# A change to a kernel

A Trainium2 kernel in Tile. Each change is traced through the code before it is run; then its result is given, and at the end why.

## The inputs

From the reference program:

~~~python
D_MODEL = 1024
BATCH = 1
SEQ = 512
DEPTH = 1
MEM_LEN = 256
EPS = 1e-6
BRANCH_WIDTH = 512
N_BRANCH = 3
A_WIDTH = BRANCH_WIDTH
A_HEADS = 8
A_HEAD_DIM = A_WIDTH // A_HEADS
A_CONV = 4
RG_C = 8.0
B_HEADS = 4
B_DK = BRANCH_WIDTH // B_HEADS
B_DV = BRANCH_WIDTH // B_HEADS
B_CONV = 4
B_CHUNK = 64
C_WIDTH = BRANCH_WIDTH
C_GROUP = 16
C_GROUPS = C_WIDTH // C_GROUP
C_STATE = 64
X_HEADS = 4
X_HEAD_DIM = D_MODEL // X_HEADS
D_FF = 3 * D_MODEL
FFN_CONV = 3
IN_SPLITS = (A_WIDTH, A_WIDTH,
             B_HEADS * B_DK, B_HEADS * B_DK,
             B_HEADS * B_DV, B_HEADS * B_DV,
             B_HEADS, B_HEADS,
             C_WIDTH,
             N_BRANCH * D_MODEL)
D_IN = sum(IN_SPLITS)
kernel_name = "hybrid_rglru_deltanet_s5_block"
~~~

The reference program's inputs, by name, type and shape:

~~~text
x: float32 [1, 512, 1024]
mem: float32 [1, 256, 1024]
mix_norm: float32 [1, 1024]
w_in: float32 [1, 1024, 6664]
b_gate: float32 [1, 3072]
a_conv_w: float32 [1, 4, 512]
a_conv_b: float32 [1, 512]
a_w_r: float32 [1, 8, 64, 64]
a_b_r: float32 [1, 512]
a_w_i: float32 [1, 8, 64, 64]
a_b_i: float32 [1, 512]
a_lam: float32 [1, 512]
b_conv_w: float32 [1, 4, 1536]
b_a_log: float32 [1, 4]
b_dt_bias: float32 [1, 4]
b_norm: float32 [1, 128]
c_lam_re: float32 [1, 32, 64]
c_lam_im: float32 [1, 32, 64]
c_log_dt: float32 [1, 32]
c_b_re: float32 [1, 32, 64, 16]
c_b_im: float32 [1, 32, 64, 16]
c_c_re: float32 [1, 32, 16, 64]
c_c_im: float32 [1, 32, 16, 64]
c_d: float32 [1, 512]
c_glu_w: float32 [1, 512, 512]
c_glu_b: float32 [1, 512]
w_branch: float32 [1, 3, 512, 1024]
w_out: float32 [1, 1024, 1024]
xa_norm: float32 [1, 1024]
mem_norm: float32 [1, 1024]
xa_w_q: float32 [1, 1024, 1024]
xa_w_kv: float32 [1, 1024, 2048]
xa_w_o: float32 [1, 1024, 1024]
ffn_norm: float32 [1, 1024]
ffn_w_up: float32 [1, 1024, 6144]
ffn_conv_w: float32 [1, 3, 6144]
ffn_conv_b: float32 [1, 6144]
ffn_w_down: float32 [1, 3072, 1024]
final_norm: float32 [1024]
~~~

## The kernel

This version passes the check below. Parts that the changes do not touch are left out, as marked.

~~~python
from contextlib import ExitStack
import numpy as np
import concourse.bass as bass
import concourse.tile as tile
from concourse import mybir
F32 = mybir.dt.float32
F32R = mybir.dt.float32r
AF = mybir.ActivationFunctionType
ALU = mybir.AluOpType
AX = mybir.AxisListType
EPS = 1e-6
GA_N = (2, 2, 0)
CH = 1.14
LV = 0.91
XW = 30.0
VW = 10.0
GW = 20.0
SPD = 30.0
NW = 20.0
MY = 8.0
RW = 9.69
IY = 1.6
VY = 2.41
RY = 2.6
M0 = 2.86
HY = 2.79
HRW = 4.0
TY = 2.4
NS, NP, WB = 18, 2, 3
WARM = 4
XA, GA, Q_, K_, V_, Z_ = 0, 4, 8, 12, 16, 20
def weight_order():
    o = [("uc", t) for t in range(4)]
    for b in (K_, Q_, V_):
        o += [("in", b + t) for t in range(4)]
        if b == Q_:
            o.insert(-3, ("ba",))
    for t in range(4):
        o += [("in", XA + t), ("in", GA + t)]
        if t == 1:
            o += [("in", Z_ + t) for t in range(4)]
    for br in (0, 2, 1):
        gt = lambda mp: [("gate", br * 8 + 2 * mp), ("gate", br * 8 + 2 * mp + 1)]
        ahead = GA_N[br]
        first = [k for mp in range(ahead) for k in gt(mp)]
        if br == 1:
            o += [("wk", m) for m in range(8)]
            o += [("wv", c, kp) for c in range(2) for kp in range(4)]
        o += first
        if br == 2:
            o += [("glu", 0), ("glu", 1)]
        for mp in range(4):
            o += (gt(mp) if mp >= ahead else []) + [("br", br, mp)]
    o += [("out", m) for m in range(8)]
    o += [("wq", m) for m in range(8)]
    o += [("wo", m) for m in range(8)]
    for half in range(2):
        for i in range(12 * half, 12 * half + 12):
            o += [("up", i), ("up", 24 + i)]
        if half == 0:
            o += [("down", mp, t) for mp in range(4) for t in range(3)]
        else:
            o += [("dn9", t) for t in range(9)] + [("dn3", t) for t in range(3)]
    return o
ORDER = weight_order()
class Layout:
    def __init__(self, items):
        self.off = {}
        n = 0
        for name, w in items:
            self.off[name] = (n, w)
            n += w
        self.n = n
PAR = Layout([
    ("g_mix", 8), ("g_xa", 8), ("g_mem", 8), ("g_ffn", 8), ("g_fin", 8),
    ("b_gate", 24), ("a_cw", 16), ("a_cb", 4), ("a_br", 4), ("a_bi", 4), ("a_lam", 4),
    ("b_cw", 48), ("b_alog", 4), ("b_dtb", 4), ("b_norm", 1),
    ("c_d", 4), ("glu_b", 4), ("f_cw", 144), ("f_cb", 48),
    ("lam_re", 32), ("lam_im", 32), ("log_dt", 32),
])
CST = Layout([("ident", 128), ("ones", 128), ("triu", 128), ("pm", 128), ("nm", 128),
              ("q32", 64)])
class Kern:
    def __init__(self, ctx, tc, ap):
        self.tc, self.nc, self.ap = tc, tc.nc, ap
        self.sd = tc.nc.sync
        p = lambda name, bufs=1, **k: ctx.enter_context(tc.tile_pool(name=name, bufs=bufs, **k))
        self.cpool = p("const")
        self.raw = p("raw", 3)
        self.whi = p("whi", WB)
        self.wlo = p("wlo", WB)
        self.slots = p("slots", NS)
        self.tmp = p("tmp", 10)
        self.small = p("small", 2)
        self.ps = p("psm", 4, space=bass.MemoryType.PSUM)
        self.pd = p("psd", 4, space=bass.MemoryType.PSUM)
        self.dr = p("dram", 1, space=bass.MemoryType.DRAM)
        self.wi = 0
        self.dma_i = 0
        self.split_i = 0
        self.rawt, self.wt = {}, {}
        self.gens = []
    def slot(self, name, dt=F32):
        return self.slots.tile([128, 2048], dt, tag="slot", name=name)
    def t512(self, name, dt=F32):
        return self.tmp.tile([128, 512], dt, tag="t", name=name)
    def psm(self, name):
        return self.ps.tile([128, 512], F32, tag="m", name=name)
    def psd(self, name):
        return self.pd.tile([128, 512], F32, tag="d", name=name)
    def par(self, name):
        o, w = PAR.off[name]
        return self.P[:, o:o + w]
    def cst(self, name):
        o, w = CST.off[name]
        return self.C[:, o:o + w]
    def act(self, out, in_, func=AF.Copy, **k):
        return self.nc.scalar.activation(out=out, in_=in_, func=func, **k)
    def tt(self, out, a, b, op, eng=None):
        return (eng or self.nc.vector).tensor_tensor(out=out, in0=a, in1=b, op=op)
    def ts(self, out, a, s1, s2=None, op0=ALU.mult, op1=None, eng=None):
        e = eng or self.nc.vector
        if op1 is None:
            return e.tensor_scalar(out=out, in0=a, scalar1=s1, scalar2=None, op0=op0)
        return e.tensor_scalar(out=out, in0=a, scalar1=s1, scalar2=s2, op0=op0, op1=op1)
    def stt(self, out, a, s, b, op0, op1):
        return self.nc.vector.scalar_tensor_tensor(out=out, in0=a, scalar=s, in1=b, op0=op0, op1=op1)
    def mm(self, out, lhsT, rhs, start, stop):
        return self.nc.tensor.matmul(out, lhsT=lhsT, rhs=rhs, start=start, stop=stop)
    def tr(self, out, in_):
        return self.nc.tensor.transpose(out, in_, self.cst("ident"))
    def start(self, g):
        e = [g, 0.0]
        self.gens.append(e)
        return e
    def pump(self, us):
        for e in list(self.gens):
            e[1] -= us
            while e[1] <= 0:
                try:
                    e[1] += next(e[0]) or 2.6
                except StopIteration:
                    self.gens.remove(e)
                    break
    def drain(self, e):
        while e in self.gens:
            self.pump(1.3)
    def mms(self, ps, ws, xs, first=True, last=True, pump=True):
        nk = len(ws)
        us = 0.216 * ps.shape[-1] / 512
        acc = 0.0
        for k in range(nk):
            for q, (l, r) in enumerate(self.passes(ws[k], xs[k])):
                self.mm(ps, l, r, first and k == 0 and q == 0, last and k == nk - 1 and q == 2)
            acc += 3 * us
            if pump and acc > 1.2:
                self.pump(acc)
                acc = 0.0
        if pump and acc:
            self.pump(acc)
    def mms3(self, ps, w, e, x, first, last):
        p = self.passes([z[:, e * 128:(e + 1) * 128] for z in w], x)
        for q, (l, r) in enumerate(p):
            self.mm(ps, l, r, first and q == 0, last and q == 2)
    def w_dma(self, upto):
        while self.dma_i < min(upto, len(ORDER)):
            i = self.dma_i
            t = self.raw.tile([128, 1024], F32, tag="raw", name=f"raw{i}")
            self.nc.sync.dma_start(out=t, in_=self.ap["wts"][i])
            self.rawt[i] = t
            self.dma_i += 1
    def w_split(self, upto):
        while self.split_i < min(upto, len(ORDER)):
            i = self.split_i
            self.w_dma(i + 1)
            r = self.rawt.pop(i)
            h = self.whi.tile([128, 1024], F32R, tag="hi", name=f"whi{i}")
            l = self.wlo.tile([128, 1024], F32R, tag="lo", name=f"wlo{i}")
            self.act(h, r)
            self.tt(l, r, h, ALU.subtract)
            self.wt[i] = (h, l)
            self.split_i += 1
    def wnext(self, key, ahead=WB - 1):
        i = self.wi
        assert ORDER[i] == key, (ORDER[i], key)
        self.wi += 1
        self.w_split(i + 1 + ahead)
        self.w_dma(self.split_i + 1)
        return self.wt.pop(i)
    @staticmethod
    def passes(w, x):
        (wh, wl), (xh, xl) = w, x
        return [(wh, xh), (wh, xl), (wl, xh)]
    def group(self, keys, xs, n=512, late=1, pump=True, kouter=False):
        nk = len(xs)
        out = []
        ws = [self.wnext(k, ahead=max(0, WB - len(keys))) for k in keys] if len(keys) > 1 else None
        pss = [self.psm(f"ps_{keys[0][0]}") for _ in keys]
        segs = [range(0, nk - late), range(nk - late, nk)] if len(keys) > 1 else [range(nk)]
        if kouter:
            segs = [range(k, k + 1) for k in range(nk)]
        for seg in segs:
            for j, key in enumerate(keys):
                w = ws[j] if ws else self.wnext(key)
                self.mms(pss[j][:, :n], [[t[:, k * 128:(k + 1) * 128] for t in w] for k in seg],
                         [xs[k] for k in seg], seg[0] == 0, seg[-1] == nk - 1, pump)
        return pss
    def split(self, hi, lo, src, scale=1.0):
        if isinstance(scale, float) and scale == 1.0:
            ins = self.act(hi, src)
            self.tt(lo, src, hi, ALU.subtract)
        else:
            ins = self.act(hi, src, scale=scale)
            self.stt(lo, src, scale, hi, ALU.mult, ALU.subtract)
        return ins
    def kx(self, name):
        t = [self.slot(f"{name}{i}") for i in range(2)]
        self.xs = t
        return [t[k // 4][:, (k % 4) * 512:(k % 4 + 1) * 512] for k in range(8)]
    def kslots(self, name, nk=8, n=512, dt=F32R):
        per = 2048 // n
        hs = [self.slot(f"{name}h{i}", dt) for i in range((nk + per - 1) // per)]
        ls = [self.slot(f"{name}l{i}", dt) for i in range((nk + per - 1) // per)]
        v = lambda s, k: s[k // per][:, (k % per) * n:(k % per + 1) * n]
        return [(v(hs, k), v(ls, k)) for k in range(nk)]
    def sumsq(self, acc, k, x, nk, n=512, apart=0, eng=None, pin=False):
        s = acc if k == 0 else self.t512("sq")[:, :n]
        ins = self.act(s, x, AF.Square)
        if pin:
            self.pin(ins)
        if k > 0 and k < nk - apart:
            self.tt(acc, acc, s, ALU.add, eng)
        return s
    def rstd(self, parts, n=512, bc=True, name="r", copy=True, pin=False):
        nt = n // 128
        ps = self.psd("ssp")
        for i, a in enumerate(parts):
            for t in range(nt):
                self.mm(ps[:, t:t + 1], a[:, t * 128:(t + 1) * 128], self.cst("ones")[:, 0:1],
                        i == 0 and t == 0, i == len(parts) - 1 and t == nt - 1)
        rt = self.small.tile([128, 4], F32, tag="rt", name="rt")
        self.act(rt[:, :nt], ps[:, :nt], AF.Sqrt, scale=1.0 / 1024, bias=self.eps)
        ins = self.nc.vector.reciprocal(out=rt[:, :nt], in_=rt[:, :nt])
        if pin:
            self.tc.keep_in_program_order(ins)
        if not bc:
            return rt, None
        return rt, self.bcast_rows(rt[:, :nt], name, copy)
    def bcast_rows(self, rt, name, copy=True):
        nt = rt.shape[1]
        dg = self.t512("diag")
        dv = dg[:, :nt * 128].rearrange("p (t c) -> p t c", t=nt)
        self.tt(dv, self.cst("ident").unsqueeze(1).to_broadcast([128, nt, 128]),
                rt.unsqueeze(2).to_broadcast([128, nt, 128]), ALU.mult)
        ps = self.psd("rbp")
        self.mm(ps[:, :nt * 128], self.cst("ones"), dg[:, :nt * 128], True, True)
        if not copy:
            return ps[:, :nt * 128]
        rb = self.small.tile([128, 512], F32, tag="rb", name="rb", bufs=1)
        self.act(rb[:, :nt * 128], ps[:, :nt * 128])
        return rb
    def run(self):
        nc = self.nc
        cp = self.cpool
        self.P = cp.tile([128, PAR.n], F32, name="par")
        self.C = cp.tile([128, CST.n], F32, name="cst")
        x = self.kx("x")
        self.eps = cp.tile([128, 1], F32, name="eps")
        xin = self.ap["xT"]
        w01 = [self.raw.tile([128, 1024], F32, tag="raw", name=f"raw{i}") for i in range(2)]
        nc.sync.dma_start(out=x[0], in_=xin[:, 0])
        nc.scalar.dma_start(out=self.P, in_=self.ap["par"])
        for k in (1, 3):
            nc.scalar.dma_start(out=x[k], in_=xin[:, k])
        for k in range(0, 8, 2):
            if k:
                nc.sync.dma_start(out=x[k], in_=xin[:, k])
            c = slice(k * 128, k * 128 + 256)
            for i in range(2):
                nc.sync.dma_start(out=w01[i][:, c], in_=self.ap["wts"][i, :, c])
            if k > 2:
                nc.sync.dma_start(out=x[k + 1], in_=xin[:, k + 1])
        self.dma_i = 2
        nc.sync.dma_start(out=self.C, in_=self.ap["cst"])
        z = self.t512("z")
        nc.vector.memset(z, 0.0)
        self.act(z[:, 511:], z[:, 510:511])
        ps = self.psd("warm")
        for i in range(WARM):
            self.mm(ps[:, :256], z[:, :128], z[:, :256], True, True)
        nc.vector.memset(self.eps, EPS)
        self.pads = []
        for i in range(NP):
            t = cp.tile([128, 515], F32, name=f"pad{i}")
            nc.vector.memset(t[:, 0:3], 0.0)
            self.pads.append(t)
        self.padi = 0
        par5 = self.s5_params()
        next(par5)
        xg = self.kslots("xg")
        acc = self.t512("acc")
        hl = [(self.whi.tile([128, 1024], F32R, tag="hi", name=f"whi{i}"),
               self.wlo.tile([128, 1024], F32R, tag="lo", name=f"wlo{i}")) for i in range(2)]
        for k in range(8):
            self.pin(self.split(*xg[k], x[k], self.par("g_mix")[:, k:k + 1]))
            if k % 2 == 0:
                c = slice(k * 128, k * 128 + 256)
                for i in range(2):
                    self.pin(self.split(hl[i][0][:, c], hl[i][1][:, c], w01[i][:, c]))
        self.wt = {0: hl[0], 1: hl[1]}
        self.split_i = 2
        for k in range(3):
            self.sumsq(acc, k, x[k], 8, pin=k == 0)
        pss = self.group([("uc", 0), ("uc", 1)], xg, kouter=True, pump=False)
        for k in range(3, 8):
            self.sumsq(acc, k, x[k], 8, pin=k == 3)
        pss += self.group([("uc", 2)], xg, pump=False)
        rt, rb = self.rstd([acc])
        self.mixer(x, xg, rb, pss, par5)
    def conv(self, ps, taps, nt, bias, out, rb=None):
        t = self.pads[self.padi % NP]
        self.padi += 1
        if rb is None:
            self.act(t[:, 3:], ps)
        else:
            self.tt(t[:, 3:], ps, rb, ALU.mult)
        if bias is None:
            self.act(out, t[:, 3:], AF.Copy, scale=taps[:, nt - 1:nt])
        else:
            self.act(out, t[:, 3:], AF.Identity, scale=taps[:, nt - 1:nt], bias=bias)
        for j in range(nt - 1):
            o = 3 - (nt - 1) + j
            self.stt(out, t[:, o:o + 512], taps[:, j:j + 1], out, ALU.mult, ALU.add)
    def mixer(self, x, xg, rb, pss, par5):
        nc = self.nc
        cp = self.cpool
        bcw = self.par("b_cw")
        self.sub_done = self.dgates_done = self.s5_done = self.br0_done = self.z_done = False
        self.mg = None
        self.uperm = self.slot("uperm")
        def s5_delta():
            yield from par5
            yield from self.s5()
            self.s5_done = True
        self.start(s5_delta())
        for i in range(4):
            ps = pss[i] if i < 3 else self.group([("uc", i)], xg)[0]
            nrj = lambda a: a.rearrange("p (n r j) -> p n r j", r=2, j=4)
            self.tt(self.uperm[:, i * 512:(i + 1) * 512].rearrange("p (j r n) -> p n r j", r=2, j=4), nrj(ps), nrj(rb), ALU.mult)
        h = self.kslots("h")
        for k in range(8):
            tk = self.t512("ht")
            self.stt(tk, x[k], self.par("g_mix")[:, k:k + 1], rb, ALU.mult, ALU.mult)
            self.split(*h[k], tk)
        self.kraw, self.qraw, self.vraw = self.slot("kraw"), self.slot("qraw"), self.slot("vraw")
        def qkv_evac(ps, t, rb=None):
            dst, h = {K_: self.kraw, Q_: self.qraw, V_: self.vraw}[t // 4 * 4], t % 4
            a = self.t512("cv")
            w = t - Q_
            self.conv(ps, bcw[:, w * 4:w * 4 + 4], 4, None, a, rb)
            self.act(dst[:, h * 512:(h + 1) * 512], a, AF.Silu)
        for t in list(range(K_, K_ + 4)) + list(range(Q_, Q_ + 4)) + list(range(V_, V_ + 4)):
            early = K_ <= t < K_ + 3
            ps = self.group([("in", t)], xg if early else h)[0]
            qkv_evac(ps, t, rb if early else None)
            if t == K_ + 3:
                self.wg = [cp.tile([128, 256], F32, name=f"wg{i}") for i in range(2)]
                for i in range(2):
                    self.wg_dma(i)
            if t == Q_:
                wh, wl = self.wnext(("ba",))
                w3, l3 = (z.rearrange("p (k c) -> p k c", k=8) for z in (wh, wl))
                self.act(w3[:, :, 8:16], l3[:, :, 8:16])
                pb = self.psd("pba")
                for k in range(8):
                    for q in range(2):
                        self.mm(pb[:16], w3[:, k, :16], h[k][q], k == 0 and q == 0, k == 7 and q == 1)
                    self.pump(0.43)
                bt = self.t512("bt")[0:16]
                self.act(bt, pb[0:16])
                pt = self.psd("pbt")
                for c in range(4):
                    self.nc.tensor.transpose(pt[:, c * 16:c * 16 + 16], bt[:, c * 128:(c + 1) * 128], self.cst("ident")[0:16, 0:16])
                self.ba = cp.tile([128, 4, 8], F32, name="ba")
                p3 = pt[:, :64].rearrange("p (c s j) -> p c s j", c=4, s=2)
                self.act(self.ba, p3[:, :, 0])
                self.tt(self.ba, self.ba, p3[:, :, 1], ALU.add)
                self.start(self.delta_gates())
        side = self.start(self.delta())
        self.ya = self.kslots("ya", 4)
        xfga = self.slot("xfga")
        rgs = []
        for i in range(4):
            ps = self.group([("in", XA + i)], h)[0]
            if i >= 2:
                self.drain(rgs[i - 2])
            xf, ga = (xfga[:, (2 * (i % 2) + z) * 512:(2 * (i % 2) + z + 1) * 512] for z in range(2))
            self.conv(ps, self.par("a_cw")[:, i * 4:i * 4 + 4], 4, self.par("a_cb")[:, i:i + 1], xf)
            ps = self.group([("in", GA + i)], h)[0]
            self.act(ga, ps, AF.Gelu_apprx_tanh)
            rgs.append(self.start(self.rglru(i, xf, ga)))
            if i == 1:
                self.z = self.slot("z")
                for j in range(4):
                    ps = self.group([("in", Z_ + j)], h)[0]
                    self.act(self.z[:, j * 512:(j + 1) * 512], ps, AF.Silu)
                self.z_done = True
        hbg = cp.tile([128, 24], F32, name="hbg")
        self.gs(hbg, self.par("b_gate"), 0.5)
        macc = [self.slot("macc0"), self.slot("macc1")]
        mv = lambda m: macc[m // 4][:, (m % 4) * 512:(m % 4 + 1) * 512]
        tga = self.slot("tga")
        def gates(br, mp):
            tg = []
            for j in range(2):
                m = 2 * mp + j
                ps = self.group([("gate", br * 8 + m)], h)[0]
                u = tga[:, m * 512:(m + 1) * 512] if br == 0 and m < 4 else self.t512("gu")
                self.act(u, ps, AF.Tanh, scale=0.5, bias=hbg[:, br * 8 + m:br * 8 + m + 1])
                tg.append(u)
            return tg
        for br in (0, 2, 1):
            tgs = [gates(br, mp) for mp in range(GA_N[br])] if br != 1 else []
            if br == 0:
                for g in rgs:
                    self.drain(g)
                y = self.ya
            elif br == 2:
                while not self.s5_done:
                    self.pump(1.3)
                self.glu()
                self.br0_done = True
                mem = self.start(self.mem_prep())
                y = self.yc
            else:
                while self.mg is None:
                    self.pump(1.3)
                self.mem_keys(mem)
                self.mem_values()
                tgs = [gates(br, mp) for mp in range(GA_N[1])]
                self.drain(side)
                y = self.yb
                msp = self.kslots("msp")
            for mp in range(4):
                tg = tgs[mp] if mp < len(tgs) else gates(br, mp)
                w = self.wnext(("br", br, mp))
                for j in range(2):
                    m = 2 * mp + j
                    ps = self.psm("psb")
                    self.mms(ps, [[t[:, (j * 4 + k) * 128:(j * 4 + k + 1) * 128] for t in w] for k in range(4)], y)
                    if br == 0:
                        self.stt(mv(m), tg[j], 1.0, ps, ALU.add, ALU.mult)
                    else:
                        t = self.t512("pr")
                        self.stt(t, tg[j], 1.0, ps, ALU.add, ALU.mult)
                        self.stt(mv(m), t, 0.5 if br == 2 else 1.0, mv(m), ALU.mult, ALU.add)
                    if br == 1:
                        self.split(*msp[m], mv(m))
        self.x = self.kx("x1")
        self.residual("out", msp, 0.5, "g_xa", first=True)
        self.attention()
    def residual(self, key, xs, scale, gname, first=False):
        acc = self.t512("acc2")
        xg = None
        groups = [[0, 1]] + [[m] for m in range(2, 8)]
        for g in groups:
            pss = self.group([(key, m) for m in g], xs, pump=False)
            for m, ps in zip(g, pss):
                if first:
                    x0 = self.t512("x0")
                    self.nc.sync.dma_start(out=x0, in_=self.ap["xT"][:, m])
                else:
                    x0 = self.x[m]
                self.stt(self.x[m], ps, scale, x0, ALU.mult, ALU.add)
                if xg is None:
                    xg = self.kslots("xg")
                self.split(*xg[m], self.x[m], self.par(gname)[:, m:m + 1])
                self.sumsq(acc, m, self.x[m], 8)
        self.xg, self.acc = xg, acc
    def delta(self):
        nc = self.nc
        sm = lambda name, w, dt=F32: self.cpool.tile([128, w], dt, name=name)
        hv = lambda t, h: t[:, h * 512:(h + 1) * 512]
        un = lambda t, h, n: t[:, h * 512 + n * 128:h * 512 + n * 128 + 128]
        u4 = lambda t: t.rearrange("p (n c) -> p n c", n=4)
        vtok = self.vraw
        ss = sm("ss", 32)
        for ti, (src, dst) in enumerate(((self.kraw, None), (self.qraw, None), (self.vraw, vtok))):
            for h in range(4):
                ps = self.psd("trp")
                for n in range(4):
                    self.tr(ps[:, n * 128:(n + 1) * 128], un(src, h, n))
                yield 0.5
                if ti < 2:
                    jk = self.t512("junk")
                    for n in range(4):
                        c = slice(n * 128, (n + 1) * 128)
                        self.act(jk[:, c], ps[:, c], AF.Square,
                                 accum_out=ss[:, ti * 16 + h * 4 + n:ti * 16 + h * 4 + n + 1])
                if ti == 2:
                    self.act(hv(dst, h), ps)
        rk, rq, nrk, br, nbr = (sm(n, 16) for n in ("rk", "rq", "nrk", "bvr", "nbr"))
        self.act(ss, ss, AF.Sqrt, bias=self.eps)
        nc.vector.reciprocal(out=ss, in_=ss)
        rk = ss[:, 0:16]
        self.ts(rq, ss[:, 16:32], 128 ** -0.5)
        self.ts(nrk, rk, -1.0)
        while not self.dgates_done:
            yield
        beta, g, gc = self.dg
        self.tt(br, beta, rk, ALU.mult)
        self.tt(nbr, br, nrk, ALU.mult)
        while not self.s5_done:
            yield
        ktok = self.slot("ktok")
        keT, qeT, kdec = self.kraw, self.qraw, ktok
        nA, qk = self.slot("nA"), self.slot("qk")
        Rl, gt, kd = sm("Rl", 16), sm("gt", 16), sm("kd", 16)
        Rs = self.slot("R")
        self.sd.dma_start(out=Rs, in_=self.gcd.rearrange("u c -> (u c)").partition_broadcast(128))
        yield RW
        for h in range(4):
            pt = self.psd("trk")
            for n in range(4):
                self.tr(pt[:, n * 128:(n + 1) * 128], un(self.kraw, h, n))
            R = E = hv(Rs, h)
            D, DT = self.t512("D"), self.t512("DT")
            gcb = gc[:, h * 4:h * 4 + 4].unsqueeze(2).to_broadcast([128, 4, 128])
            self.tt(u4(DT), u4(R), gcb, ALU.subtract)
            self.tt(u4(D), u4(DT), self.cst("pm").unsqueeze(1).to_broadcast([128, 4, 128]), ALU.add)
            self.tt(u4(DT), u4(DT), self.cst("nm").unsqueeze(1).to_broadcast([128, 4, 128]), ALU.add)
            self.act(Rl[:, h * 4:h * 4 + 4], R[:, 127::128])
            self.act(E, R, AF.Exp)
            self.act(D, D, AF.Exp, scale=-1.0)
            self.act(DT, DT, AF.Exp)
            pk, pq = self.psd("pk"), self.psd("pq")
            for n in range(4):
                c = slice(n * 128, (n + 1) * 128)
                self.mm(pk[:, c], un(self.kraw, h, n), un(self.kraw, h, n), True, True)
                self.mm(pq[:, c], un(self.kraw, h, n), un(self.qraw, h, n), True, True)
            yield 0.5
            for n in range(4):
# ... lines 543 to 551 left out
        dA = self.dr.tile([16, 4, 32, 32], F32, name="dA")
        dX = self.dr.tile([2, 16, 4, 32, 16], F32, name="dX")
# ... lines 554 to 580 left out
        X = self.slot("X")
# ... lines 582 to 587 left out
        Z = self.Zi = self.slot("Zi")
# ... lines 589 to 596 left out
        for gi in range(2):
# ... lines 598 to 603 left out
            Q = self.t512("Qt")
# ... lines 605 to 623 left out
        for gi in range(2):
# ... lines 625 to 629 left out
            Q = self.t512("Qt")
# ... lines 631 to 644 left out
        S = None
        vt = lambda n: vtok.rearrange("p (h n c) -> p h n c", h=4, n=4)[:, :, n, :]
        for n in range(4):
# ... lines 648 to 670 left out
            for h in range(4):
                c = slice(h * 128, (h + 1) * 128)
                if S is not None:
                    self.mm(po[:, c], un(qeT, h, n), S[:, c], True, False)
                self.mm(po[:, c], un(qk, h, n), vn[:, c], S is None, True)
            yield CH
            if n < 3:
# ... lines 678 to 684 left out
                S = Sn
# ... lines 686 to 693 left out
        self.tt(o3, o3, rqn, ALU.mult)
        self.act(oss, oss, AF.Sqrt, scale=1.0 / 128, bias=self.eps)
        nc.vector.reciprocal(out=oss, in_=oss)
        self.tt(o3, o3, rqn, ALU.mult)
# ... lines 698 to 713 left out
    def gt(self, out, a, b, op):
        return self.pin(self.nc.gpsimd.tensor_tensor(out=out, in0=a, in1=b, op=op))
    def gs(self, out, a, s1, s2=None, op0=ALU.mult, op1=None):
        return self.pin(self.ts(out, a, s1, s2, op0, op1, eng=self.nc.gpsimd))
    def gz(self, out, v=0.0):
        return self.pin(self.nc.gpsimd.memset(out, v))
    def pin(self, ins):
        self.tc.keep_in_program_order(ins)
        return ins
    def exp(self, out, x, k, r, e):
        M = 12582912.0
# ... lines 725 to 740 left out
    def delta_gates(self):
        sm = lambda name, w: self.cpool.tile([128, w], F32, name=name)
# ... lines 743 to 745 left out
        bv = lambda t: t.rearrange("p (h n) -> p h n", h=4)
        self.act(bv(beta), ba[:, :, 0:4].rearrange("p c h -> p h c"), AF.Tanh, scale=0.5)
        self.gs(xs[:, 16:20], self.par("a_lam"), -1.0)
        self.gs(t[:, 20:24], self.par("b_alog"), 1.0)
# ... lines 750 to 758 left out
        yield SPD
        self.pin(self.nc.vector.reciprocal(out=s, in_=s))
        self.gt(s, s, t[:, w], ALU.mult)
        self.gt(s2, s, s, ALU.mult)
# ... lines 763 to 787 left out
        self.gcd = self.dr.tile([16, 128], F32, name="gcd")
# ... lines 789 to 791 left out
    def wg_dma(self, i):
        self.sd.dma_start(out=self.wg[i % 2], in_=self.ap["wrg"][i])
    def rglru(self, i, xf, ga):
# ... lines 795 to 804 left out
        t, u, a, b = (self.t512(f"rg{q}") for q in range(4))
        self.act(t, pr, AF.Tanh, scale=0.5, bias=self.hbr[:, c])
        self.act(b, pi, AF.Tanh, scale=0.5, bias=self.hbi[:, c])
        self.act(a, t, AF.Exp, scale=self.n4[:, c], bias=self.n4[:, c])
        self.act(u, t, AF.Tanh, scale=self.s4[:, c], bias=self.s4[:, c])
        self.act(t, a, AF.Square)
        self.stt(b, b, 1.0, xf, ALU.add, ALU.mult)
        yield 2.6
        self.stt(u, t, 1.0, u, ALU.add, ALU.mult)
        self.act(u, u, AF.Sqrt, scale=0.25)
        nc.vector.memset(u[:, 0:1], 0.5)
        yield 2.6
# ... lines 817 to 821 left out
    def s5_params(self):
# ... lines 823 to 825 left out
        def sm(w):
            o = _o[0]
            _o[0] += w
            assert _o[0] <= 2048
            return s5p[:, o:o + w]
        self.s5P = self.cpool.tile([128, 304], F32, name="s5P")
        self.BC = self.slot("BC")
        lr, li, ld = self.par("lam_re"), self.par("lam_im"), self.par("log_dt")
        W = 32
# ... lines 835 to 840 left out
        M = 12582912.0
# ... lines 842 to 851 left out
        yield 0
        self.sd.dma_start(out=self.BC, in_=self.ap["bc"])
        self.pin(self.act(tnh, x, AF.Tanh, scale=0.5))
        self.pin(self.act(sn, r, AF.Sin))
        self.pin(self.act(hs, r, AF.Sin, scale=0.5))
        gt(hs, hs, hs, ALU.mult)
        gs(hs, hs, 2.0)
# ... lines 859 to 863 left out
        AR, AI = sm(5 * W), sm(5 * W)
# ... lines 865 to 870 left out
        def cmul(outr, outi, xr, xi, yr, yi, n):
            v = lambda t: t[:, :n * W].rearrange("p (t g) -> p t g", t=n)
            b = lambda t: t.unsqueeze(1).to_broadcast([128, n, W])
            gt(v(T1), xr, b(yr), ALU.mult)
            gt(v(T2), xi, b(yi), ALU.mult)
            gt(outr, v(T1), v(T2), ALU.subtract)
            gt(v(T1), xr, b(yi), ALU.mult)
            gt(v(T2), xi, b(yr), ALU.mult)
            gt(outi, v(T1), v(T2), ALU.add)
# ... lines 880 to 886 left out
        yield 14
        self.pin(nc.vector.reciprocal(out=dn, in_=dn))
        gt(t1, ar1, lr, ALU.mult)
        gt(t2, ai, li, ALU.mult)
# ... lines 891 to 896 left out
        FR, FI = sm(4 * W), sm(4 * W)
# ... lines 898 to 936 left out
    def s5_tables(self):
        gt, gs = self.gt, self.gs
        u_re, u_im, rho = (self.s5P[:, 256 + 16 * z:272 + 16 * z] for z in range(3))
        rot = self.slot("rot")
        C, S = (t.rearrange("p (q m) -> p q m", q=16) for t in (rot[:, :1024], rot[:, 1024:]))
        self.s5R = (C, S, rho)
        self.gz(C[:, :, 0], 1.0)
        self.gz(S[:, :, 0], 0.0)
        gs(C[:, :, 1], u_re, 1.0)
        gs(S[:, :, 1], u_im, 1.0)
        self.s5_double(1, 16, gt)
    def s5_double(self, n, top, tt):
        C, S, _ = self.s5R
        K1, K2 = (self.t512(z).rearrange("p (q m) -> p q m", q=16) for z in ("k1", "k2"))
        while n < top:
            w = min(n, 63 - n)
            a, b = slice(1, w + 1), slice(n + 1, n + w + 1)
            bc = lambda t: t[:, :, n:n + 1].to_broadcast([128, 16, w])
            k1, k2 = K1[:, :, :w], K2[:, :, :w]
            tt(k1, C[:, :, a], bc(C), ALU.mult)
            tt(k2, S[:, :, a], bc(S), ALU.mult)
            tt(C[:, :, b], k1, k2, ALU.subtract)
            tt(k1, C[:, :, a], bc(S), ALU.mult)
            tt(k2, S[:, :, a], bc(C), ALU.mult)
            tt(S[:, :, b], k1, k2, ALU.add)
            n += w
    def s5(self):
# ... lines 964 to 967 left out
        ud = self.dr.tile([32, 16, 4, 128], F32, name="ud")
# ... lines 969 to 971 left out
        Q1, Q2 = self.s5Q
        self.act(CC[up], CC[up], scale=-1.0)
        yield 6
        U = self.slot("U")
# ... lines 976 to 982 left out
        G = self.s5G
# ... lines 984 to 996 left out
        for e in range(5):
# ... lines 998 to 1018 left out
            if e > 0:
# ... lines 1020 to 1023 left out
                ta, tb = (self.t512(n).rearrange("p (o q n) -> p o q n", o=2, q=4) for n in ("wa", "wb"))
                bc = lambda c: c.unsqueeze(3).to_broadcast([128, 2, 4, 64])
                b2 = lambda v: v.unsqueeze(1).to_broadcast([128, 2, 4, 64])
                self.tt(ta, bc(c4[:, :, 0, q4]), b2(ve[:, 0, q4]), ALU.mult)
                self.tt(tb, bc(c4[:, :, 1, q4]), b2(ve[:, 1, q4]), ALU.mult)
                self.tt(ta, ta, tb, ALU.add)
                for i in range(2):
                    self.tt(wd[:, i, q4], ta[:, i], pn[i][:, 1], ALU.add)
            yield VY
        F = [self.slot("F0"), self.slot("F1")]
        for t in F:
            self.gz(t, 0.0)
        kd = self.dr.tile([16, 32, 4, 16], F32, name="kd5")
# ... lines 1037 to 1041 left out
        T = self.slot("T")
# ... lines 1043 to 1067 left out
        for n, top in ((16, 32), (32, 63)):
            self.s5_double(n, top, lambda *a: self.pin(self.tt(*a)))
            yield TY
        C, S, rho = self.s5R
        fl = lambda t: t.rearrange("p q m -> p (q m)")
        for e in range(4):
# ... lines 1074 to 1076 left out
            D = self.t512("D5")[:, :256].rearrange("p (q m) -> p q m", q=4)
# ... lines 1078 to 1095 left out
        Y = T
        yd = self.dr.tile([32, 16, 4, 128], F32, name="yd")
        for e in range(4):
            q4 = slice(4 * e, 4 * e + 4)
            H = [self.t512(f"H{i}") for i in range(2)]
            h4 = [t.rearrange("p (q r n) -> p r q n", q=4, r=2) for t in H]
            ta, tb = (self.t512(n).rearrange("p (o q n) -> p o q n", o=2, q=4)[:, :, :, :63] for n in ("ha", "hb"))
            bc = lambda i: c4[:, :, i, q4].unsqueeze(3).to_broadcast([128, 2, 4, 63])
            b2 = lambda i: wd[:, i, q4, :63].unsqueeze(1).to_broadcast([128, 2, 4, 63])
            self.tt(ta, bc(0), b2(0), ALU.mult)
            self.tt(tb, bc(1), b2(1), ALU.mult)
            self.tt(ta, ta, tb, ALU.add)
            for o in range(2):
# ... lines 1109 to 1114 left out
            for u in range(4):
                c = slice((4 * e + u) * 128, (4 * e + u + 1) * 128)
                d = slice(u * 128, (u + 1) * 128)
                self.mm(ps[:, d], F[0][:, c], H[0][:, d], True, False)
                self.mm(ps[:, d], F[1][:, c], H[1][:, d], False, False)
                self.mm(ps[:, d], T[:, c], U[:, c], False, True)
                yield 0.65
            self.act(Y[:, e * 512:(e + 1) * 512], ps)
# ... lines 1123 to 1144 left out
    def glu(self):
        hb = self.cpool.tile([128, 4], F32, name="hglu")
        self.gs(hb, self.par("glu_b"), 0.5)
        yc = self.kslots("yc", 4)
        for mp in range(2):
            w = self.wnext(("glu", mp))
            for j in range(2):
# ... lines 1152 to 1154 left out
                t, y = self.t512("gl"), self.t512("yg")
                self.act(t, ps, AF.Tanh, scale=0.5, bias=hb[:, m:m + 1])
                self.tt(y, *self.ygs[m], ALU.add)
                self.stt(t, t, 1.0, y, ALU.add, ALU.mult)
# ... lines 1159 to 1162 left out
    def mem_keys(self, mem):
        self.ks = self.kslots("ks", 8, 256)
        for m in range(8):
            ps = self.group([("wk", m)], self.mg, n=256)[0]
            self.drain(mem)
            t = self.t512("kt")[:, :256]
            self.tt(t, ps[:, :256], self.rbm[:, :256], ALU.mult)
            self.split(*self.ks[m], t)
# ... lines 1171 to 1188 left out
    def attention(self):
        nc = self.nc
        x1g, acc = self.xg, self.acc
        ks = self.ks
        vh, vl = self.vs
        rt, _ = self.rstd([acc], bc=False)
        sc16 = self.small.tile([128, 4], F32, tag="sc16", name="sc16")
        self.ts(sc16, rt, 1.0 / 16)
        qs, os_ = {}, {}
        nmx, sums = (self.cpool.tile([128, 16], F32, name=n) for n in ("nmx", "sums"))
        def two(name):
            t = self.slot(name, F32R)
            c = lambda i: t[:, i * 512:(i + 1) * 512]
            return [(c(0), c(1)), (c(2), c(3))]
        def head(h):
            pt = [self.psd(f"ptr{i}") for i in range(2)]
            probs = []
            for tp in range(2):
# ... lines 1207 to 1219 left out
                for t2 in range(2):
                    t = tp * 2 + t2
                    self.act(e[:, t2 * 256:(t2 + 1) * 256], ps[:, t2 * 256:(t2 + 1) * 256], AF.Exp,
                             scale=sc16[:, t:t + 1], bias=nmx[:, i0 + t2:i0 + t2 + 1],
                             accum_out=sums[:, i0 + t2:i0 + t2 + 1])
                nc.vector.reciprocal(out=sums[:, i0:i0 + 2], in_=sums[:, i0:i0 + 2])
# ... lines 1226 to 1261 left out
    def ffn(self):
        nc = self.nc
        xg, acc = self.xg, self.acc
        fw, fb = self.par("f_cw"), self.par("f_cb")
        for half in range(2):
            act = self.kslots("act", 12)
            for i in range(12 * half, 12 * half + 12):
                if i == 0:
                    pss = self.group([("up", 0), ("up", 24)], xg, pump=False)
                    _, self.rb = self.rstd([acc])
                else:
                    pss = [self.group([("up", t)], xg, pump=False)[0] for t in (i, 24 + i)]
                uu = []
                for ps, t in zip(pss, (i, 24 + i)):
                    u = self.t512("fu")
                    self.conv(ps, fw[:, t * 3:t * 3 + 3], 3, fb[:, t:t + 1], u, self.rb)
                    uu.append(u)
                self.act(uu[0], uu[0], AF.Gelu_apprx_tanh)
# ... lines 1280 to 1307 left out
        def products(th, order):
            for m, k in order:
                self.mms3(v(th, m), ws[k], m, [t[:, half[th]] for t in act[9 + k]],
                          k == 0 and m % 2 == 0, k == 2 and m % 2 == 1)
        def add(th, ms):
            parts = [accs[th]]
            for m in ms:
                xm = self.x[m][:, half[th]]
                self.tt(xm, v(th, m), xm, ALU.add)
                s = self.sumsq(accs[th], m, xm, 8, 256, apart=1 + th, eng=nc.gpsimd)
                if m >= 7 - th:
                    parts.append(s)
                self.act(xm, xm, scale=self.par("g_fin")[:, m:m + 1])
            return parts
        def out(th, rb, ms, pin=False):
            for m, n in ms:
                xm = self.xs[m // 4].rearrange("p (m n) -> p m n", m=4)[:, m % 4:m % 4 + n, half[th]]
                ins = self.tt(xm, xm, rb.unsqueeze(1).to_broadcast([128, n, 256]), ALU.mult)
                if pin:
                    self.tc.keep_in_program_order(ins)
                nc.sync.dma_start(out=self.ap["out"][:, m:m + n, half[th]], in_=xm)
        dummy = self.small.tile([128, 4], F32, tag="rt", name="dummy")
        self.tc.keep_in_program_order(self.act(dummy[:, :1], self.eps, AF.Sqrt))
        products(0, [(m, k) for k in range(3) for m in range(8)])
        parts = add(0, range(8))
        products(1, [(m, k) for m in range(4) for k in range(3)])
        add(1, range(4))
        banks[1] += [self.psm("psdn") for _ in range(2)]
        _, rb0 = self.rstd(parts, n=256, copy=False)
        out(0, rb0, ((0, 2), (2, 2), (4, 2)))
        products(1, [(m, k) for m in range(4, 8) for k in range(3)])
        rt, _ = self.rstd(add(1, range(4, 8)), n=256, bc=False, pin=True)
        rb1 = self.bcast_rows(rt[:, :2], "r", copy=False)
        out(0, rb0, ((6, 2),), True)
        out(1, rb1, ((0, 1), (1, 1), (2, 2), (4, 2), (6, 2)))
    def mem_prep(self):
# ... lines 1344 to 1347 left out
        mg = [tuple(sl[k // 4][:, (2 * (k % 4) + z) * 256:(2 * (k % 4) + z + 1) * 256] for z in range(2)) for k in range(8)]
        acc = self.t512("macc")[:, :256]
        ms = [self.t512("mem") for _ in range(4)]
        for i, m in enumerate(ms):
            nc.scalar.dma_start(out=m, in_=self.ap["memT"][:, i * 512:(i + 1) * 512])
        yield MY
        for k in range(8):
            xk = ms[k // 2][:, k % 2 * 256:(k % 2 + 1) * 256]
            ins = self.split(*mg[k], xk, self.par("g_mem")[:, k:k + 1])
            if k == 0:
                self.tc.keep_in_program_order(ins)
            self.sumsq(acc, k, xk, 8, 256)
            if k % 2:
                yield 1.0
        self.gz(self.Zi[:, :1])
        self.mg = mg
        rt, _ = self.rstd([acc], n=256, bc=False)
        yield RY
        rb = self.bcast_rows(rt[:, :2], "rm")
        self.rtm = self.cpool.tile([128, 2], F32, name="rtm")
        self.rbm = self.cpool.tile([128, 256], F32, name="rbm")
        nc.vector.tensor_copy(self.rtm, rt[:, :2])
        nc.vector.tensor_copy(self.rbm, rb[:, :256])
def body(tc, ap):
    with ExitStack() as ctx:
        Kern(ctx, tc, ap).run()
# ... lines 1374 to 1377 left out
    def lt(w, c0, k0=0, nk=8):
        return w[k0 * 128:(k0 + nk) * 128, c0:c0 + 128].reshape(nk, 128, 128).transpose(1, 0, 2)
# ... lines 1380 to 1421 left out
    def put(name, a):
        o, w = CST.off[name]
        c[:, o:o + w] = a
# ... lines 1425 to 1433 left out
def host_arrays(inputs):
    inputs = {k: np.asarray(v) for k, v in inputs.items()}
    par = np.zeros((128, PAR.n), np.float32)
    def put(name, a):
        o, w = PAR.off[name]
        par[:, o:o + w] = np.asarray(a).reshape(128, w)
# ... lines 1440 to 1453 left out
    put("b_alog", np.tile(inputs["b_a_log"][0], (128, 1)))
    put("b_dtb", np.tile(inputs["b_dt_bias"][0], (128, 1)))
# ... lines 1456 to 1460 left out
    put("lam_re", np.tile(inputs["c_lam_re"][0].T, (2, 1)))
    put("lam_im", np.tile(inputs["c_lam_im"][0].T, (2, 1)))
    put("log_dt", np.tile(inputs["c_log_dt"][0], (128, 1)))
# ... lines 1464 to 1468 left out
    two = lambda a: np.tile(a.reshape(64, 512), (2, 1))
    c_re, c_im = inputs["c_c_re"][0], inputs["c_c_im"][0]
    cc = np.concatenate([c.transpose(2, 0, 1).reshape(64, 512) for c in (c_re, c_im)], axis=0)
    cs = [c.reshape(16, 2, 16, 64).transpose(1, 3, 0, 2).reshape(128, 256) for c in (c_re, c_im)]
    bc = np.concatenate([two(inputs["c_b_re"][0].transpose(1, 0, 2)), two(inputs["c_b_im"][0].transpose(1, 0, 2)), cc] + cs, axis=1)
    tr = lambda a: np.ascontiguousarray(a.T.reshape(8, 128, -1).transpose(1, 0, 2))
    return {
# ... lines 1476 to 1480 left out
        "wrg": np.ascontiguousarray(wrg.transpose(2, 0, 1, 3)).reshape(4, 128, 256),
        "bc": np.ascontiguousarray(bc),
    }
def kernel(**inputs):
    import concourse.bacc as _bacc
    from concourse.bass_utils import run_bass_kernel_spmd as _run
    arrays = host_arrays(inputs)
    nc = _bacc.Bacc("TRN2", target_bir_lowering=False, num_devices=1, dynamic_dma_scratch_size=4096)
    ap = {n: nc.dram_tensor(n, a.shape, F32, kind="ExternalInput").ap() for n, a in arrays.items()}
    ap["out"] = nc.dram_tensor("out", (128, 8, 512), F32, kind="ExternalOutput").ap()
    with tile.TileContext(nc, schedule_with_timeline_sim=True) as tc:
        body(tc, ap)
    r = _run(nc, [arrays], core_ids=[0])
    o = r.results[0]["out"]
    return np.ascontiguousarray(o.transpose(1, 0, 2).reshape(1024, 512).T).reshape(1, 512, 1024)
~~~

## The check

Each version is built for the chip and then run in the instruction-level simulator with its race detector on. The run must end, and the outputs must be finite and agree with the reference within bounds. A version can fail by a data race, a semaphore race, a deadlock, NaN or inf, wrong values, a read of memory that it has not written, or a refusal by the build. The simulator fills memory that was never written with NaN and refuses most reads of bytes that still belong to an earlier tile. Tile gives a tile its slot at its first write; tiles of one tag take their slots in the order in which the code first writes them, while other ready work may be reordered; a deadlock over slots is found when the kernel is built. The race detector takes semaphore waits and drains, with what follows from them, as order. Queue order serves between TensorE's matmuls and transposes, except in the row-tile case below; on another engine it does not order a compute instruction's write after an earlier compute instruction's read, whatever the distance. It also counts as data races, when nothing orders them, two engines on one PSUM bank and 32-partition quadrant, reads included; two matmuls from different row tiles of one tiling mode into one bank and quadrant; and two Pool instructions in which different Q7 cores both read or both write the same 16 partitions, the cores being counted from each operand's start partition. A wait on an engine's compute instruction covers its earlier compute instructions. Most reads of SBUF or PSUM bytes last written under another tensor's name are refused, padding included.

## Change 1, to the kernel above

~~~diff
--- before.py
+++ after.py
@@ -231,7 +231,7 @@
         if k > 0 and k < nk - apart:
             self.tt(acc, acc, s, ALU.add, eng)
         return s
-    def rstd(self, parts, n=512, bc=True, name="r", copy=True, pin=False):
+    def rstd(self, parts, n=512, bc=True, name="r", copy=True, pin=False, then=None):
         nt = n // 128
         ps = self.psd("ssp")
         for i, a in enumerate(parts):
@@ -239,7 +239,9 @@
                 self.mm(ps[:, t:t + 1], a[:, t * 128:(t + 1) * 128], self.cst("ones")[:, 0:1],
                         i == 0 and t == 0, i == len(parts) - 1 and t == nt - 1)
         rt = self.small.tile([128, 4], F32, tag="rt", name="rt")
-        self.act(rt[:, :nt], ps[:, :nt], AF.Sqrt, scale=1.0 / 1024, bias=self.eps)
+        ins = self.act(rt[:, :nt], ps[:, :nt], AF.Sqrt, scale=1.0 / 1024, bias=self.eps)
+        if then:
+            then()
         ins = self.nc.vector.reciprocal(out=rt[:, :nt], in_=rt[:, :nt])
         if pin:
             self.tc.keep_in_program_order(ins)
@@ -315,7 +317,7 @@
         for k in range(3, 8):
             self.sumsq(acc, k, x[k], 8, pin=k == 3)
         pss += self.group([("uc", 2)], xg, pump=False)
-        rt, rb = self.rstd([acc])
+        rt, rb = self.rstd([acc], then=lambda: next(par5))
         self.mixer(x, xg, rb, pss, par5)
     def conv(self, ps, taps, nt, bias, out, rb=None):
         t = self.pads[self.padi % NP]
@@ -339,6 +341,7 @@
         self.mg = None
         self.uperm = self.slot("uperm")
         def s5_delta():
+            yield 14
             yield from par5
             yield from self.s5()
             self.s5_done = True
~~~

### Trace

1. The hunks, in order.
 - `rstd` gains `then=None`, with no buffer attached.
 - Inside `rstd`, the Sqrt result is bound to `ins`, and `then()` runs between the Sqrt and the reciprocal on `rt` (pool small, tag "rt", 2 bufs).
 - `run` passes `then=lambda: next(par5)`, which advances `s5_params` while `rt`, `acc`, bank "ssp" and the slots x, xg and BC are in play.
 - `s5_delta` gains a leading `yield 14`, which touches only pump time.

2. How far does the extra `next` go? `next(par5)` in `run` stops at a first yield. The printed one is `yield 0`, and the next printed one is `yield 14`, just before `self.pin(nc.vector.reciprocal(out=dn, in_=dn))`. The lambda therefore emits the BC load, Tanh, the two Sin, the Pool work and `cmul`, then stops. `s5_params` is partly left out (823-825, 835-840, 842-851, 859-863, 865-870, 880-886), so an unseen line there is not guessed at.

3. Is anything emitted twice or lost? `yield from par5` on a generator already started resumes where it stands, so `dn` is inverted once and each earlier line was emitted once. StopIteration cannot leave the lambda, because printed code with `yield 14` still lies ahead.

4. Pump accounting. Before, the first pump with cost u made the entry -u, ran the head and added 14. Now the first pump makes it -u, meets the new `yield 14` and again holds 14-u. One detail: `next(e[0]) or 2.6` treats the old `yield 0` as 2.6 only when pumped, and that yield was consumed directly in both versions. The later emission points of s5, delta and delta_gates are thus the same.

5. Who writes `rt` before the reciprocal? The Sqrt writes `rt[:, :4]` from `ps[:, :4]`, whose four columns the ones matmuls wrote. The head does not name `rt`; printed operands include tnh, x, sn, r and hs. The first `ins` is overwritten by the reciprocal's, so `if pin:` still pins the reciprocal. Every other caller leaves `then` at None and takes the old path.

6. Slot order. `self.BC = self.slot("BC")` is created before the first yield, but its first write is `dma_start(out=self.BC, ...)`. Formerly that came after the uperm writes for i = 0, 1, 2, during the ("uc", 3) group. Now it precedes uperm. Can that exhaust tag "slot"? By then x takes 2, xg takes 4 (two hi, two lo) and s5p at most 1: 7. BC makes 8 and uperm 9 of 18. Then h adds 4 for 13, and kraw, qraw, vraw bring 16. Up to uperm the total is equal in either order and no release is needed, so no slot cycle arises here.

7. Tag "t" has 10 buffers. `acc` is live, `z` feeds only the activation on its own last column and the warm matmuls, and the sq tiles are released by their adds. `diag` is first written after the head. If T1 and T2 came from this tag, acc, T1, T2 and diag would be 4 live tiles, leaving room. Where T1 and T2 are made is left out.

8. PSUM: "ssp" is read only by the Sqrt; the printed head uses ScalarE, Pool and a DMA on SBUF, so no bank is taken between. Pool's ban on PSUM, stated in the Trainium skill's PSUM page, is met by the printed operands. ScalarE's read of ssp comes through Tile's dependency on the matmuls.

9. Could pinned order deadlock? Pinned Tanh and Sin now come after the pinned Square of k=3 and before mixer's instructions. Their inputs were emitted before `yield 0`. The unpinned Sqrt depends on `acc`, whose adds come from earlier Squares. Every dependency points backward in emission, and BC's slot is free, so no cycle closes.

10. New neighbours. `gt(hs, hs, hs)` follows the Sin that writes hs; Tile tracks that write and read and supplies the wait. The reciprocal on `rt` follows the Sqrt likewise. The GPSIMD page warns that consecutive Pool instructions are no barrier between Q7 cores; the printed head ops use full-partition views, so each core keeps its own 16 partitions, and no data crosses to another core.

11. Is state from `mixer` needed early? The printed head uses self.BC, self.ap, self.sd and the par views. self.BC and self.s5P are bound before the first stop, and self.P is loaded at the start of `run`. The flags reset in `mixer` (s5_done, dgates_done) are not named in it, so resetting them afterwards erases nothing printed.

12. Weighing: the change moves one block earlier and keeps the pump schedule. The riskiest new access is the BC load before uperm's first write, closed by the count of 9 of 18 slots. No printed line leads to a fault, so the forecast is a pass, with the remaining doubt in the unseen `s5_params` lines.

Verdict before the run: it passes the check (chance of passing: 90 in 100).

### Result

The version passed the check.

## Why change 1 passed

A near version deadlocked:

~~~text
DeadlockException: Deadlock detected!
Tile Zi_3012 (needed by I-3150, InstMemset from kernel.py::721) is waiting for a slot of tag 'slot' of pool 'slots' (bufs=18); all of that tag's slots are held by X_3002, hh0_494, hh1_495, hl0_496, hl1_497, kraw_530, ktok_2342, macc0_2082, macc1_2083, mg0_3029, mg1_3030, nA_2343, qk_2344, qraw_531, vraw_532, ych0_2768, ycl0_2769, z_1644.
Tile whi57_3571 (needed by I-3573, InstActivation from kernel.py::118) is waiting for a slot of tag 'hi' of pool 'whi' (bufs=3); all of that tag's slots are held by whi54_3315, whi55_3399, whi56_3468.
[cut]
~~~

From that version to this one:

~~~diff
--- before.py
+++ after.py
@@ -342,4 +342,5 @@
         self.uperm = self.slot("uperm")
         def s5_delta():
+            yield 14
             yield from par5
             yield from self.s5()
~~~

The version passes. The easiest place to break it was the pacing of the side generators against the slots of tag 'slot'. The lambda consumes the head of `s5_params` early, so that generator is next due at what follows its own printed `yield 14`. The new `yield 14` in `s5_delta` replaces the wait that the lambda consumed. By `e[1] += next(e[0]) or 2.6`, the first pump of u gives 14 - u, as before. The rest of `par5`, then `s5` and the `s5_done` that releases `delta`, keep their emission points. Only the head moves, to a place where BC finds a free slot.

The near version differs by that line alone. Its first pump goes straight into the rest of `par5`, 14 µs of pump budget sooner. The message shows the end: Zi, first written by a Memset, waits while X, four h tiles, kraw, qraw, vraw, ktok, nA, qk, z, two macc, two yc and mg0 and mg1 hold all 18 slots. Likely the shifted interleaving let Zi's first write come while too many of these tiles still held slots; which release was blocked is not printed. The weight wait on tag 'hi' is likely a follow-on. The rule on slots at first write comes from the statement of the check, the limit of 18 from `NS` and the message.

On a chip. No chip run of this version is shown, and a pass in the simulator leaves that open.

The trace in hindsight. Step 4 decided it: it computed 14 - u before and after and concluded that the later emission points stay the same, which is exactly what the near version loses. The trace did not connect this to slots, though. Step 6 counted only the early holders, up to 16 of 18, and step 12 named the BC load as the riskiest access, while the near run filled the pool much later, at Zi. Steps 2 and 7 rested on left-out lines: the unseen body of `s5_params` and the place where T1 and T2 are made. The pass settles those doubts as far as the check goes: the early head causes no fault there, in slots or in pinned order.

To carry over. When a change consumes part of a cooperatively pumped generator early, check that the pump budget of the consumed yield is put back, because the later first writes of slot tiles in that generator, and in code that waits for it, shift with it. Count the slots at the late, crowded point as well as at the moved block.
